# A change to a kernel

A Trainium2 kernel in raw Bass. Each change is traced through the code before it is run; then its result is given, and at the end why.

## The inputs

From the reference program:

~~~python
D_MODEL = 1024
BATCH = 1
SEQ = 256
DEPTH = 1
MLA_HEADS = 8
MLA_Q_RANK = 384
MLA_KV_RANK = 256
MLA_NOPE = 64
MLA_ROPE = 32
MLA_V = 64
MLA_SCALE = 1.0 / math.sqrt(MLA_NOPE + MLA_ROPE)
ROPE_THETA = 10000.0
FOX_HEADS = 8
FOX_DIM = 64
FOX_SCALE = 1.0 / math.sqrt(FOX_DIM)
D_FF = 2816
CONV_WIDTH = 3
BLOCK_Q = 128
EPS = 1e-6
N_ADA = 6
IN_SPLITS = (
    MLA_Q_RANK,
    MLA_KV_RANK,
    MLA_ROPE,
    FOX_HEADS * FOX_DIM,
    FOX_HEADS * FOX_DIM,
    FOX_HEADS * FOX_DIM,
    FOX_HEADS,
    D_MODEL,
    D_MODEL,
)
D_IN = sum(IN_SPLITS)
IN_OFFSETS = tuple(int(v) for v in np.cumsum(IN_SPLITS)[:-1])
D_MIX = D_MODEL
D_CONV = D_MIX // 2
D_ATTN = D_MIX - D_CONV
CONV_GROUPS = 8
HEAD_DIM = 64
V_DIM = 2 * HEAD_DIM
N_HEADS = D_ATTN // V_DIM
Q_WIDTH = N_HEADS * 2 * HEAD_DIM
D_IN_2 = 3 * D_CONV + 2 * Q_WIDTH + N_HEADS * V_DIM
Q_BLOCK = 128
N_EXPERT_GROUPS = 4
EXPERTS_PER_GROUP = 8
TOP_K = 2
D_EXPERT = D_MODEL // 2
_drawn_inputs = setup_inputs
def setup_inputs(seed=0):
    out = dict(first_inputs(seed))
    for name, value in second_inputs(seed + 1).items():
        if name != "x":
            out[name + "_2"] = value
    return out
def setup_inputs(seed=0):
    import zlib
    import numpy as np
    out = dict(_drawn_inputs(seed))
    spreads = {}
    factors = {'q_norm_g': 3.365,
     'kv_norm_g': 2.671,
     'conv_b': 3.641,
     'q_norm_g_2': 2.728,
     'k_norm_g_2': 3.502,
     'lambda_k2_2': 3.998,
     'conv_out_g_2': 11.115,
     'attn_subln_g_2': 12.358,
     'ffn_norm_g_2': 5.17}
    for name, (base, spread) in spreads.items():
        noise = np.random.default_rng([zlib.crc32(name.encode()), seed]).standard_normal(out[name].shape)
        drawn = base * np.exp(spread * noise) if base else spread * noise
        out[name] = __import__('jax').numpy.asarray(drawn.astype(out[name].dtype))
    for name, factor in factors.items():
        out[name] = (out[name] * factor).astype(out[name].dtype)
    return out
~~~

## The kernel

This version passes the check below. Parts that the changes do not touch are left out, as marked.

~~~python
import math
from contextlib import ExitStack
import numpy as np
import concourse.bass as bass
from concourse import mybir
F32 = mybir.dt.float32
F32R = mybir.dt.float32r
I32 = mybir.dt.int32
ALU = mybir.AluOpType
ACT = mybir.ActivationFunctionType
AX_X = mybir.AxisListType.X
P = 128
SEQ = 256
TT = SEQ // P
D = 1024
KD = D // P
# ... lines 17 to 19 left out
HEADS = 8
# ... lines 21 to 23 left out
ATT = HEADS * VDIM
# ... lines 25 to 43 left out
ROW = {}
_at = 0
for _name, _n in (("c", 8), ("b_ada", 48), ("mix_g", 8), ("q_g", 3), ("kv_g", 2), ("ffn_g", 8), ("fin_g", 8),
                  ("attn_g2", 8), ("conv_w2", 12), ("conv_out_g2", 4), ("subln", 1), ("ffn_g2", 8),
                  ("qg2", 1), ("kg2", 1), ("lam", 4)):
    ROW[_name] = _at
    _at += _n
assert _at <= P
ROW["conv_w0"], ROW["conv_w1"], ROW["conv_w2_ff"], ROW["conv_b"] = P, P + 2 * FT, 2 * P, 2 * P + 2 * FT
ROWS_TOTAL = 16 * (13 + 3 + 4 + 4)
# ... lines 54 to 59 stand in the diff
    for _ in range(3):
        e = math.floor(math.log2(rest))
        q = 2.0 ** (e - 7)
        parts.append(math.floor(rest / q) * q)
        rest -= parts[-1]
    return parts + [float(np.float32(rest))]
def build(nc, t, out):
    ctx = ExitStack()
    sems = {}
    def S(name):
        if name not in sems:
            sems[name] = ctx.enter_context(nc.semaphore(name))
        return sems[name]
    def sb(name, shape, dt=F32):
        return ctx.enter_context(nc.sbuf_tensor(name, shape, dt))
    with ctx:
        ps = ctx.enter_context(nc.psum_tensor("ps", [P, 8, 512], F32))
# ... lines 77 to 82 left out
        hH = sb("hH", [P, KD, SEQ], F32R)
        hL = sb("hL", [P, KD, SEQ], F32R)
        aH = sb("aH", [P, 12, SEQ], F32R)
        aL = sb("aL", [P, 12, SEQ], F32R)
        xT = sb("xT", [P, KD, SEQ])
# ... lines 88 to 90 left out
        colT = sb("colT", [P, 3 * P])
        adaT = sb("adaT", [P, 6 * KD])
        cact = sb("cact", [P, KD])
        scale_m = sb("scale_m", [P, KD])
        scale_f = sb("scale_f", [P, KD])
        scale_2 = sb("scale_2", [P, KD])
        r12 = sb("r12", [P, TT])
        ident = sb("ident", [P, P])
# ... lines 99 to 107 left out
        bf_b = sb("bf_b", [P, HEADS])
# ... lines 109 to 143 left out
        prob = wc[:, 0:1152].rearrange("p (b n) -> p b n", b=3)
        pT = wc[:, 1152:1920].rearrange("p (b n) -> p b n", b=2)
# ... lines 146 to 159 left out
        kn = flatE[:, 4096:5120].rearrange("p (t n) -> p t n", t=TT)
# ... lines 161 to 185 left out
        hnH = aH[:, 0:8, :].rearrange("p a b -> p (a b)").rearrange("p (t d) -> p t d", t=TT)
        hnL = aL[:, 0:8, :].rearrange("p a b -> p (a b)").rearrange("p (t d) -> p t d", t=TT)
# ... lines 188 to 197 left out
        def rows_of(w, c0, n, k0=0, kn=None):
            v = w.rearrange("(k p) n -> p k n", p=P)
            return v[:, k0:(kn or v.shape[1] - k0) + k0, c0:c0 + n]
        items = []
        def item(name, kn, n, srcs, per_chunk, acc=None):
            chunks = [(k, min(per_chunk, kn - k)) for k in range(0, kn, per_chunk)] if per_chunk else []
            items.append({"name": name, "kn": kn, "n": n, "srcs": srcs, "chunks": chunks, "acc": acc})
        def ada_item(third, i):
            item(f"ada{third}{i}", 2, 2048, [(0, 2048, rows_of(W["w_ada"], 2048 * third, 2048, 2 * i, 2))], 0)
        o = np.cumsum([0, Q_RANK, KV_RANK + ROPE, 512, 512, 520, 512, 512, 512, 512]).tolist()
        win = {nm: (o[i], o[i + 1] - o[i]) for i, nm in enumerate(["cq", "ckv", "fq", "fk", "fv", "g0", "g1", "g2", "g3"])}
        def in_item(nm, acc):
            c0, n = win[nm]
            item(nm, KD, n, [(0, n, rows_of(W["w_in"], c0, n))], 2, acc)
        def half_item(nm, i, w, kn, n, acc):
            item(f"{nm}{i}", kn, n, [(0, n, rows_of(W[w], n * i, n))], 2, acc)
        for i in range(4):
            ada_item(0, i)
# ... lines 216 to 218 left out
        ada_item(1, 0)
        in_item("fk", 2)
        ada_item(1, 1)
        in_item("fv", 0)
        ada_item(1, 2)
        half_item("uq", 0, "w_uq", 3, 384, 2)
        half_item("uq", 1, "w_uq", 3, 384, 0)
        half_item("ukv", 0, "w_ukv", 2, 512, 2)
        ada_item(1, 3)
# ... lines 228 to 237 stand in the diff
            item(f"up{j}", KD, 512, [(0, 256, rows_of(W["w_up"], 256 * j, 256)),
                                     (256, 256, rows_of(W["w_up"], D_FF + 256 * j, 256))], 2, 2 - 2 * (j % 2))
        def wide_item(nm, w, k0, kn):
            item(nm, kn, D, [(0, D, rows_of(W[w], 0, D, k0, kn))], 1)
# ... lines 242 to 250 left out
        for nm, c, acc in (("q2", 3, 0), ("k2", 4, 2), ("v2", 5, 0), ("xc", 0, 2), ("cg", 2, 0), ("bg", 1, 0)):
            item(nm, KD, 512, [(0, 512, rows_of(W["w_in_2"], 512 * c, 512))], 2, acc)
        wide_item("w2o_attn", "w_out_2", 4, 4)
        wide_item("w2o_conv", "w_out_2", 0, 4)
        IT = {}
        n_chunk = n_ada = 0
        loaded = [0] * SLOTS
        for i, it in enumerate(items):
# ... lines 259 to 262 left out
            n_chunk += len(it["chunks"])
            it["c1"] = n_chunk
            n_ada += not it["chunks"]
            it["ada"] = n_ada
            IT[it["name"]] = it
        base_loaded = list(loaded)
        def slot_view(it):
            return slot(it["slot"])[:, 0:it["kn"] * it["n"]].rearrange("p (k n) -> p k n", n=it["n"])
        def raw_chunk(it, ci):
            k0, kn = it["chunks"][ci]
            return slot(it["slot"])[:, k0 * it["n"]:(k0 + kn) * it["n"]], kn * it["n"]
        GATE_STEPS = [a for a in range(2 * HEADS) if a % 4 != 3]
        def split_gate(split, i):
            if i < 12:
                split(f"g{1 + i // 4}", i % 4, i % 4 + 1)
            else:
                split(f"om{(i - 12) // 2}", i % 2, i % 2 + 1)
# ... lines 280 to 285 left out
        def _(sp):
            for i, it in enumerate(items):
                if i >= RING1:
                    before = items[i - RING1]
                    if before["chunks"]:
# ... lines 291 to 295 left out
            def load_pair(e, wait):
                for part, w in enumerate((w_gate, w_upx, w_downx)):
                    if wait is not None:
                        sp.wait_ge(S("expert_used"), wait + part)
                    for j in range(2):
                        s = 2 * part + j
                        kn = 8 if part < 2 else 4
# ... lines 303 to 308 left out
            for s in (0, 1, 2, 4, 5, 3):
                part, j = divmod(s, 2)
                if s < RING1:
                    last = max((it for it in items if it["slot"] == s), key=lambda it: it["c1"])
                    sp.wait_ge(S("chunk_low"), last["c1"])
# ... lines 314 to 374 left out
        def _(act):
# ... lines 376 to 380 left out
            def split(name, a=0, b=None):
                it = IT[name]
                for ci in range(a, len(it["chunks"]) if b is None else b):
                    c = it["c0"] + ci
                    if ci == 0:
                        act.wait_ge(S(f"slot{it['slot']}_loaded"), it["loaded"])
                    if c >= CHUNKS:
                        act.wait_ge(S("chunk_used"), c - CHUNKS + 1)
                    src, n = raw_chunk(it, ci)
                    nc.scalar.activation(wh[:, c % CHUNKS, 0:n], src, ACT.Copy).then_inc(S("chunk_high"), 1)
            def done(name):
                act.wait_ge(S("chunk_used"), IT[name]["c1"])
# ... lines 393 to 423 left out
            def norm_square(n, k, ready):
                act.wait_ge(S("xT_ready"), ready)
# ... lines 426 to 438 left out
            nc.scalar.activation(cact[:], colT[:, ROW["c"]:ROW["c"] + KD], ACT.Silu).then_inc(S("cact"), 1)
# ... lines 440 to 457 left out
            for i in range(2):
                nc.scalar.activation(fqT[:, 2 * i:2 * i + 2, :].rearrange("p a b -> p (a b)"), ps[:, IT["fq"]["acc"] + i, :],
                                     ACT.Copy, scale=FOX_SCALE).then_inc(S("fq_out"), 1)
# ... lines 461 to 463 left out
            for i in range(2):
                nc.scalar.activation(fkT[:, 2 * i:2 * i + 2, :].rearrange("p a b -> p (a b)"), ps[:, IT["fk"]["acc"] + i, :],
                                     ACT.Copy).then_inc(S("fk_out"), 1)
# ... lines 467 to 469 left out
            for j in range(5):
                act.wait_ge(S("lat_turned"), j // 2 + 1)
                g = colT[:, ROW["q_g"] + j:ROW["q_g"] + j + 1]
                nc.scalar.activation(aH[:, j, :], ps[:, 4 + j // 2, 256 * (j % 2):256 * (j % 2) + 256], ACT.Copy, scale=g)\
# ... lines 474 to 480 left out
            def uq_out(i):
                for tt in range(TT):
                    nc.scalar.activation(q_tok[:, tt, 4 * i:4 * i + 4, :].rearrange("p h n -> p (h n)"),
                                         ps[:, IT[f"uq{i}"]["acc"] + tt, 0:384], ACT.Copy).then_inc(S("uq_out"), 1)
            def ukv_out(i):
                for tt in range(TT):
                    kv = ps[:, IT[f"ukv{i}"]["acc"] + tt, :].rearrange("p (h n) -> p h n", h=4)
                    nc.scalar.activation(k_tok[:, tt, 4 * i:4 * i + 4, 0:NOPE], kv[:, :, 0:NOPE], ACT.Copy)\
                        .then_inc(S("ukv_out"), 1)
                    nc.scalar.activation(v_tok[:, tt, 256 * i:256 * i + 256].rearrange("p (h n) -> p h n", h=4),
                                         kv[:, :, NOPE:NOPE + VDIM], ACT.Copy).then_inc(S("ukv_out"), 1)
# ... lines 492 to 501 left out
            def gate_out(j):
# ... lines 503 to 505 left out
                for i in range(2):
                    nc.scalar.activation(sig[:, 4 * j + 2 * i:4 * j + 2 * i + 2, :].rearrange("p a b -> p (a b)"),
                                         ps[:, IT[f"g{j}"]["acc"] + i, :], ACT.Copy).then_inc(S("gate_out"), 1)
            split("g1", 0, 2)
            gate_out(0)
            for i in range(4):
                act.wait_ge(S("k_turned"), i + 1)
                nc.scalar.activation(kT[0:QK, 2 * i:2 * i + 2, :].rearrange("p a b -> p (a b)"), ps[0:QK, 6 + i % 2, :],
                                     ACT.Copy).then_inc(S("kT_out"), 1)
            def exps(a):
                act.wait_ge(S("att_max"), a + 1)
                for tt, (c0, n) in enumerate(((0, P), (P, 2 * P))):
                    v = prob[:, a % 3, c0:c0 + n]
                    nc.scalar.activation(v, v, ACT.Exp, bias=nmax[:, a % 3, tt:tt + 1],
                                         accum_out=rsum[:, a % 3, tt:tt + 1]).then_inc(S("att_exp"), 1)
            def turn_out(a):
# ... lines 522 to 531 stand in the diff
            for a in range(N1):
                if a + 1 < N1:
                    exps(a + 1)
                if a in GATE_STEPS:
                    split_gate(split, GATE_STEPS.index(a) + CHUNKS - 1)
                turn_out(a)
                if a in GATE_STEPS and GATE_STEPS.index(a) % 4 == 3:
                    gate_out(1 + GATE_STEPS.index(a) // 4)
                if a >= 2 and a % 2 == 0:
                    o_high(a // 2 - 1)
            split("om1", 1)
            o_high(HEADS - 1)
            for i in range(2):
                split(f"of{i}")
# ... lines 546 to 550 left out
            for m in range(KD):
                act.wait_ge(S("y_ready"), m // 2 + 1)
                nc.scalar.activation(hH[:, m, :], yF[:, m, :], ACT.Copy).then_inc(S("y_high"), 1)
            split("wo1")
            split("up0", 0, 3)
            norm_squares(1)
            split("up0", 3)
            norm_high(1, adaT[:, SH_F:SH_F + KD])
            def conv_first(j):
# ... lines 560 to 562 left out
                for m in range(4):
                    tile = 2 * j + m if m < 2 else FT + 2 * j + m - 2
                    nc.scalar.activation(conv[:, j % 2, m, :], ps[:, IT[f"up{j}"]["acc"] + m // 2, 256 * (m % 2):256 * (m % 2) + 256],
                                         ACT.Identity, scale=colT[:, ROW["conv_w2_ff"] + tile:ROW["conv_w2_ff"] + tile + 1],
                                         bias=colT[:, ROW["conv_b"] + tile:ROW["conv_b"] + tile + 1]).then_inc(S("conv_1"), 1)
# ... lines 568 to 571 left out
            def ff_high(j):
                act.wait_ge(S("act_f"), j + 1)
                if j >= UP_A:
                    act.wait_ge(S("chunk_used"), IT["dn2"]["c1"])
                k = 2 * j if j < UP_A else 2 * (j - UP_A)
                nc.scalar.activation(aH[:, k:k + 2, :], actF[:, j % 2], ACT.Copy).then_inc(S("ff_high"), 1)
# ... lines 578 to 598 left out
            for k in range(KD):
                norm_square(2, k, XT_BASE[2] + k + 1)
                nc.scalar.activation(n_t[:, k, :], xT[:, k, :], ACT.Square,
                                     scale=colT[:, ROW["fin_g"] + k:ROW["fin_g"] + k + 1]).then_inc(S("norm_sq"), 1)
# ... lines 603 to 616 left out
            for tt in range(TT):
                nc.scalar.activation(v2[:, tt, :], ps[:, IT["v2"]["acc"] + tt, :], ACT.Copy).then_inc(S("v2_out"), 1)
# ... lines 619 to 622 left out
            for i in range(2):
                nc.scalar.activation(cz[:, 2 * i:2 * i + 2, :].rearrange("p a b -> p (a b)"), ps[:, IT["xc"]["acc"] + i, :],
                                     ACT.Copy).then_inc(S("xc_out"), 1)
            for i in range(2):
                act.wait_ge(S("k2_turned"), i + 1)
                nc.scalar.activation(kT2[:, 2 * i:2 * i + 2, :].rearrange("p a b -> p (a b)"), ps[:, 6 + i, :], ACT.Copy,
                                     scale=colT[:, ROW["kg2"]:ROW["kg2"] + 1]).then_inc(S("kT2_out"), 1)
            N2 = 2 * N_HEADS2
            def turn_out2(h):
# ... lines 632 to 634 left out
                nc.scalar.activation(pT[:, h % 2, :], ps[:, 4 + h % 2, 0:3 * P], ACT.Copy).then_inc(S("diff_pT"), 1)
            w2c = ROW["conv_w2"]
            exps(N1)
            for st in range(N2):
# ... lines 639 to 646 left out
                if st == 4:
                    act.wait_ge(S("cg_out"), 2)
                    for m in range(4):
                        nc.scalar.activation(cy[:, m, :], cz[:, m, :], ACT.Copy, scale=colT[:, w2c + 8 + m:w2c + 9 + m])\
# ... lines 651 to 656 left out
            for i in range(2):
                act.wait_ge(S("o2_turned"), i + 1)
                nc.scalar.activation(aH[:, 4 + 2 * i:6 + 2 * i, :].rearrange("p a b -> p (a b)"), ps[:, 4 + i, :], ACT.Copy,
# ... lines 660 to 662 left out
            nc.scalar.activation(aH[:, 0:4, :], mixF, ACT.Copy).then_inc(S("mix_high"), 1)
            split("w2o_conv", 2)
            norm_squares(4)
            for i in range(4):
                act.wait_ge(S("hn_turned"), i + 1)
                nc.scalar.activation(hnH[:, i // 2, 512 * (i % 2):512 * (i % 2) + 512], ps[:, 4 + i % 2, :], ACT.Copy)\
                    .then_inc(S("hn_high"), 1)
            for i in range(4):
                act.wait_ge(S("res_turned"), i + 1)
                nc.scalar.activation(y_acc[:, i // 2, 512 * (i % 2):512 * (i % 2) + 512], ps[:, i, :], ACT.Copy)\
# ... lines 673 to 677 left out
            def gather_out(first, count):
                for i in range(4):
                    act.wait_ge(S("gathered"), count + i)
                    nc.scalar.activation(xg[:, 2 * i:2 * i + 2, :].rearrange("p a b -> p (a b)"), ps[:, 6 + i % 2, :], ACT.Copy)\
                        .then_inc(S("xg_out"), 1)
            act.wait_ge(S("npass_ready"), 1)
            n = act.value_load(npass[0:1, 0:1], min_val=1, max_val=SEQ // CAP)
            with act.Fori(0, n) as p:
                gather_out(True, p * (4 * TURNS + 4) + 1)
                with act.Fori(0, TURNS) as g:
                    turn = p * TURNS + g
                    act.wait_ge(S("put_turned"), turn + 1)
                    nc.scalar.activation(putT.rearrange("p a b -> p (a b)"), ps[:, 5, :], ACT.Copy).then_inc(S("putT_out"), 1)
                    for r in range(2):
# ... lines 692 to 696 left out
                        nc.scalar.activation(eactT.rearrange("p a b -> p (a b)"), ps[:, 2, :], ACT.Copy).then_inc(S("e_actT"), 1)
                        act.wait_ge(S("expert_used"), turn * 6 + 3 * r + 3)
                        nc.scalar.activation(eout, ps[:, 3:5, :].rearrange("p a b -> p (a b)"), ACT.Copy)\
                            .then_inc(S("e_out"), 1)
        @block.tensor
# ... lines 702 to 708 stand in the diff
                main = n if n > 520 else min(n, 512)
                k0, kn = it["chunks"][ci]
                c = it["c0"] + ci
# ... lines 712 to 717 stand in the diff
                    if by_token:
                        for tt in range(TT):
                            ts = slice(tt * P, tt * P + P)
                            o_ = ps[:, b0 + tt, 0:main]
                            mm(o_, xh[:, k, ts], h[:, 0:main], st, False)
                            mm(o_, xl[:, k, ts], h[:, 0:main], False, False)
                            ins = mm(o_, xh[:, k, ts], l[:, 0:main], False, sp_)
                            if n > main:
                                o_ = ps[:, 4, tt * (n - main):(tt + 1) * (n - main)]
                                mm(o_, xh[:, k, ts], h[:, main:n], st and tt == 0, False)
                                mm(o_, xl[:, k, ts], h[:, main:n], False, False)
                                ins = mm(o_, xh[:, k, ts], l[:, main:n], False, sp_)
                    else:
                        for m in range(n // P):
                            cs = slice(m * P, m * P + P)
                            o_ = ps[:, b0 + m // 2, 256 * (m % 2):256 * (m % 2) + 256]
                            mm(o_, h[:, cs], xh[:, k, :], st and m % 2 == 0, False)
                            mm(o_, h[:, cs], xl[:, k, :], False, False)
# ... lines 736 to 745 stand in the diff
                w = slot_view(it)
                for kk in range(2):
                    k = 2 * i + kk
                    for q in range(4):
                        ins = mm(ps[32 * q:32 * q + 1, 7, :], cact[:, k:k + 1], w[:, kk, 512 * q:512 * q + 512],
                                 k == 0, k == KD - 1)
                ins.then_inc(S("ada_used"), 1)
            def ada_turn(third):
                pe.wait_ge(S("ada_row"), third + 1)
                for s in range(4):
                    ins = nc.tensor.transpose(ps[:, 6, s * P:s * P + P], ada_rows[third][:, s * P:s * P + P], ident[:])
                ins.then_inc(S("ada_turned"), 1)
            def norm_sums(n, bank):
                for k in range(KD):
                    pe.wait_ge(S("norm_sq"), SQ_BASE[n] + (2 * k + 1 if n == 2 else k + 1))
                    ins = mm(ps[:, bank, 0:SEQ], ones, n_sq[:, k, :], k == 0, k == KD - 1)
                    if n == 2:
                        pe.wait_ge(S("norm_sq"), SQ_BASE[n] + 2 * k + 2)
                        ins = mm(ps[:, bank, SEQ:2 * SEQ], ones, n_t[:, k, :], False, k == KD - 1)
                ins.then_inc(S("norm_sum"), 1)
            def norm_spread(ready, count, src, bank, c0=0):
                pe.wait_ge(S(ready), count)
                for tt in range(TT):
                    ins = mm(ps[:, bank, c0 + tt * P:c0 + tt * P + P], src[:, tt:tt + 1].to_broadcast([P, P]), ident[:],
# ... lines 770 to 773 left out
            for i in range(3):
                ins = nc.tensor.transpose(ps[:, 0, i * P:i * P + P], rows[:, i, :], ident[:])
            ins.then_inc(S("rows_turned"), 1)
            pe.wait_ge(S("x_loaded"), 16)
            for i in range(4):
                for kk in range(2):
                    for tt in range(TT):
                        k = 2 * i + kk
                        ins = nc.tensor.transpose(ps[:, 1 + i, 256 * kk + P * tt:256 * kk + P * tt + P],
                                                  x_tok[:, tt, k * P:k * P + P], ident[:])
# ... lines 784 to 788 left out
            for i in range(4):
                ada_part(0, i)
            ada_turn(0)
            linear("cq", hH, hL, True, ready=("norm_in", [IN_BASE[0] + k + 1 for k in range(KD)]))
# ... lines 793 to 796 left out
            ada_part(1, 0)
# ... lines 798 to 805 left out
            for j in range(5):
                for tt in range(TT):
                    src = cqkv[:, tt, j * P:j * P + P]
                    ins = nc.tensor.transpose(ps[:, 4 + j // 2, 256 * (j % 2) + P * tt:256 * (j % 2) + P * tt + P], src, ident[:])
# ... lines 810 to 820 left out
            linear("uq0", aH, aL, True)
            pe.wait_ge(S("fv_out"), 2)
            linear("uq1", aH, aL, True)
            pe.wait_ge(S("uq_out"), 2)
            linear("ukv0", aH[:, 3:5], aL[:, 3:5], True)
            ada_part(1, 3)
            pe.wait_ge(S("uq_out"), 4)
            linear("ukv1", aH[:, 3:5], aL[:, 3:5], True)
            pe.wait_ge(S("ukv_out"), 4)
            pe.wait_ge(S("f_out"), 2)
            for ci in range(4):
                if ci == 1:
                    ada_turn(1)
                chunk("g0", ci, hH, hL, False)
            pe.wait_ge(S("rope_done"), 1)
            for i in range(4):
                for src, bank, sem, free in ((q_tok, 4, "q_turned", "qT_out"), (k_tok, 6, "k_turned", "kT_out")):
                    if i >= 2:
                        pe.wait_ge(S(free), i - 1)
                    elif bank == 6 and i == 0:
                        pe.wait_ge(S("ada_cols"), 2)
                    for hh in range(2):
                        for tt in range(TT):
                            c0 = 256 * hh + P * tt
                            ins = nc.tensor.transpose(ps[0:QK, bank + i % 2, c0:c0 + P], src[:, tt, 2 * i + hh, :], ident[:])
                    ins.then_inc(S(sem), 1)
            def scores(a):
                if a >= 2:
                    pe.wait_ge(S("att_in"), a - 1)
                h = a % HEADS
                for tt, (c0, n) in enumerate(((0, P), (P, 2 * P))):
                    o_ = ps[:, 2 + a % 2, c0:c0 + n]
                    qs = slice(tt * P, tt * P + P)
                    if a < HEADS:
                        r = slice(64 * (h % 2), 64 * (h % 2) + 64)
                        mm(o_, fqT[r, h // 2, qs], fkT[r, h // 2, 0:n], tt == 0, False)
                        ins = mm(o_, ident[0:HEADS, h:h + 1].to_broadcast([HEADS, P]), nFT[:, 0:n], False, True)
                    else:
                        ins = mm(o_, qT[0:QK, h, qs], kT[0:QK, h, 0:n], tt == 0, True)
# ... lines 860 to 869 stand in the diff
                j = a // 2
                if a % 2 == 0 and j >= 2:
                    pe.wait_ge(S("o_low"), j - 1)
# ... lines 873 to 880 stand in the diff
            pe.wait_ge(S("qT_out"), 4)
            pe.wait_ge(S("kT_out"), 4)
            pe.wait_ge(S("ukv_out"), 8)
            scores(0)
            scores(1)
            for a in range(N1):
                if a + 2 < N1:
                    scores(a + 2)
                if a in GATE_STEPS:
                    i = GATE_STEPS.index(a)
                    if i and i % 4 == 0:
                        pe.wait_ge(S("gate_out"), 2 * (i // 4) + 2)
                    chunk(f"g{1 + i // 4}", i % 4, hH, hL, False)
# ... lines 894 to 916 stand in the diff
            norm_spread("norm_rstd", 2, rstd, 5)
            for j in range(UP_A):
                if j >= 2:
                    pe.wait_ge(S("act_f"), j - 1)
                linear(f"up{j}", hH, hL, False, ready=("norm_in", [IN_BASE[1] + k + 1 for k in range(KD)]) if j == 0 else None)
            for i in range(3):
                pe.wait_ge(S("ff_low"), 2 * i + 2)
                linear(f"dn{i}", aH[:, 4 * i:4 * i + 4], aL[:, 4 * i:4 * i + 4], False, 4, i == 0, False)
# ... lines 925 to 927 left out
            for i in range(3, 6):
                pe.wait_ge(S("ff_low"), min(2 * i + 2, 11))
                k = 4 * (i - 3)
                linear(f"dn{i}", aH[:, k:k + 4], aL[:, k:k + 4], False, 4, False, i == 5)
# ... lines 932 to 934 left out
            norm_spread("norm_r12", 1, r12, 3, SEQ)
            linear("q2", hH, hL, True, ready=("norm_in", [IN_BASE[3] + k + 1 for k in range(KD)]))
# ... lines 937 to 945 left out
            for src, bank, ready, sem in ((qn, 4, "qn", "q2_turned"), (kn, 6, "kn", "k2_turned")):
                pe.wait_ge(S(ready), 1)
                for i in range(2):
                    for hh in range(2):
                        for tt in range(TT):
                            h = 2 * i + hh
                            ins = nc.tensor.transpose(ps[:, bank + i, 256 * hh + P * tt:256 * hh + P * tt + P],
                                                      src[:, tt, h * P:h * P + P], ident[:])
                    ins.then_inc(S(sem), 1)
            def scores2(a):
# ... lines 956 to 959 left out
                for tt, (c0, n) in enumerate(((0, P), (P, 2 * P))):
                    ins = mm(ps[:, 2 + a % 2, c0:c0 + n], qT2[r, h, tt * P:tt * P + P], kT2[r, h, 0:n], tt == 0, True)
                ins.then_inc(S("att_logits"), 1)
            def turn2(h):
# ... lines 964 to 966 left out
                for i, c0 in enumerate((0, P, 2 * P)):
                    ins = nc.tensor.transpose(ps[:, 4 + h % 2, i * P:i * P + P], prob[:, (N1 + 2 * h) % 3, c0:c0 + P], ident[:])
                ins.then_inc(S("diff_turned"), 1)
            def values2(h):
# ... lines 971 to 976 left out
                mm(ps[:, 6 + h % 2, P:2 * P], pT[:, h % 2, 2 * P:3 * P], v2[:, 1, vs], False, True).then_inc(S("diff_pv"), 1)
# ... lines 978 to 1127 left out
        def _(dve):
# ... lines 1129 to 1134 left out
            def split(name, a=0, b=None):
                it = IT[name]
                for ci in range(a, len(it["chunks"]) if b is None else b):
                    c = it["c0"] + ci
                    dve.wait_ge(S("chunk_high"), c + 1)
                    src, n = raw_chunk(it, ci)
                    V.tensor_tensor(wl[:, c % CHUNKS, 0:n], src, wh[:, c % CHUNKS, 0:n].bitcast(F32), ALU.subtract)\
                        .then_inc(S("chunk_low"), 1)
            def done(name):
                dve.wait_ge(S("chunk_used"), IT[name]["c1"])
            def mean_sq(dst, src, width, sem):
                V.tensor_scalar(dst, src, 1.0 / width, EPS, ALU.mult, ALU.add).then_inc(S(sem), 1)
            def norm_mean(bank):
                link(V.tensor_tensor(n_diag, ps[:, bank, 0:SEQ].rearrange("p (t n) -> p t n", t=TT),
                                     ident[:].unsqueeze(1).to_broadcast([P, TT, P]), ALU.mult))
                link(V.tensor_reduce(ssq[:, 0:TT], n_diag, AX_X, ALU.add))
                mean_sq(ms[:, 0:TT], ssq[:, 0:TT], D, "norm_ms")
            def norm_apply(n, bc, scale, shift, beside=None):
                def low(k):
                    dve.wait_ge(S("norm_high"), IN_BASE[n] + k + 1)
                    if shift is None:
                        ins = V.tensor_tensor(hL[:, k, :], n_t[:, k, :], hH[:, k, :].bitcast(F32), ALU.subtract)
                    else:
                        ins = V.scalar_tensor_tensor(out=hL[:, k, :], in0=n_t[:, k, :], scalar=shift[:, k:k + 1],
                                                     in1=hH[:, k, :].bitcast(F32), op0=ALU.add, op1=ALU.subtract)
# ... lines 1160 to 1175 left out
            V.tensor_copy(colT[:], ps[:, 0, 0:3 * P]).then_inc(S("cols"), 1)
# ... lines 1177 to 1188 left out
            link(V.tensor_scalar(trig[:, 1], trig[:, 1], magic, None, ALU.add))
            link(V.tensor_scalar(trig[:, 1], trig[:, 1], magic, None, ALU.subtract))
            cur = trig[:, 0]
            for part in two_pi_parts():
                link(V.scalar_tensor_tensor(out=trig[:, 2], in0=trig[:, 1], scalar=-part, in1=cur, op0=ALU.mult, op1=ALU.add))
# ... lines 1194 to 1196 left out
            link(V.tensor_tensor(scale_2[:], colT[:, ROW["fin_g"]:ROW["fin_g"] + KD], colT[:, ROW["attn_g2"]:ROW["attn_g2"] + KD],
                                 ALU.mult))
            dve.wait_ge(S("norm_sum"), 1)
            norm_mean(4)
            dve.wait_ge(S("rope_sin"), 2)
# ... lines 1202 to 1215 stand in the diff
                .then_inc(S("ada_cols"), 1)
            dve.wait_ge(S("ada_cols"), 1)
            dve.wait_ge(S("norm_bc"), 1)
            norm_apply(0, ps[:, 5, 0:SEQ], scale_m, adaT[:, SH_M:SH_M + KD], "cq")
            split("ckv")
            done("cq")
            for tt in range(TT):
                V.tensor_copy(cqkv[:, tt, 0:Q_RANK], ps[:, IT["cq"]["acc"] + tt, 0:Q_RANK]).then_inc(S("lat_copied"), 1)
            split("fq", 0, 2)
            done("ckv")
            for tt in range(TT):
                V.tensor_copy(cqkv[:, tt, Q_RANK:CKQ], ps[:, IT["ckv"]["acc"] + tt, 0:CKQ - Q_RANK]).then_inc(S("lat_copied"), 1)
            split("fq", 2)
            dve.wait_ge(S("lat_sq"), 4)
            link(V.tensor_scalar(ms[:, 0:2], ssq[:, 0:2], 1.0 / Q_RANK, EPS, ALU.mult, ALU.add))
# ... lines 1231 to 1233 left out
            for j, (c0, n) in enumerate(((0, Q_RANK), (Q_RANK, KV_RANK))):
# ... lines 1235 to 1242 left out
            link(V.tensor_tensor(fz[:, 0], ps[:, 4, 0:TT * HEADS].rearrange("p (t h) -> p t h", t=TT),
                                 bf_b[:].unsqueeze(1).to_broadcast([P, TT, HEADS]), ALU.add))
# ... lines 1245 to 1247 left out
            for tt in range(TT):
                V.tensor_copy(fv_tok[:, tt, :], ps[:, IT["fv"]["acc"] + tt, :]).then_inc(S("fv_out"), 1)
            for j in range(5):
                dve.wait_ge(S("lat_high"), min(2 * (j // 2) + 2, 5))
                g = colT[:, ROW["q_g"] + j:ROW["q_g"] + j + 1]
                V.scalar_tensor_tensor(out=aL[:, j, :], in0=ps[:, 4 + j // 2, 256 * (j % 2):256 * (j % 2) + 256], scalar=g,
                                       in1=aH[:, j, :].bitcast(F32), op0=ALU.mult, op1=ALU.subtract).then_inc(S("lat_low"), 1)
            dve.wait_ge(S("fz_ln"), 1)
            V.tensor_tensor(fz[:, 2], fz[:, 0], fz[:, 1], ALU.subtract).then_inc(S("logf"), 1)
            dve.wait_ge(S("f_cum"), 2)
            V.tensor_copy(f_tok[:].rearrange("p t h -> p (t h)"), ps[:, 6, 256:256 + TT * HEADS]).then_inc(S("f_out"), 1)
            V.tensor_scalar(nFT[:], ps[0:HEADS, 5, 0:256], -1.0, None, ALU.mult).then_inc(S("f_out"), 1)
            split("uq1")
# ... lines 1261 to 1266 stand in the diff
            def rope(x1, x2, cos_b, sin_b, tmp_a, tmp_b, last_sem):
                V.tensor_tensor(tmp_a, x2, sin_b, ALU.mult)
                link(V.tensor_tensor(tmp_b, x1, sin_b, ALU.mult))
                V.tensor_tensor(x1, x1, cos_b, ALU.mult)
                link(V.tensor_tensor(x2, x2, cos_b, ALU.mult))
                V.tensor_tensor(x1, x1, tmp_a, ALU.subtract)
                ins = V.tensor_tensor(x2, x2, tmp_b, ALU.add)
# ... lines 1274 to 1282 left out
            for tt in range(TT):
                V.tensor_copy(k_tok[:, tt, :, NOPE:QK], cqkv[:, tt, r0:r0 + ROPE].unsqueeze(1).to_broadcast([P, HEADS, ROPE]))
            dve.wait_ge(S("uq_out"), 4)
            ta = wc[:, 1408:1664].rearrange("p (t h n) -> p t h n", t=TT, h=HEADS)
            tb = wc[:, 1664:1920].rearrange("p (t h n) -> p t h n", t=TT, h=HEADS)
            cos_b = cos_t.unsqueeze(2).to_broadcast([P, TT, HEADS, HALF])
            sin_b = sin_t.unsqueeze(2).to_broadcast([P, TT, HEADS, HALF])
# ... lines 1290 to 1295 left out
            def logits_in(a):
# ... lines 1297 to 1300 left out
                if 3 <= a < 2 * HEADS + 3:
                    dve.wait_ge(S("att_turned"), min(a - 2, 2 * HEADS))
                if a >= 2 * HEADS + 3:
                    dve.wait_ge(S("diff_turned"), (a - 3 - 2 * HEADS) // 2 + 1)
                bank = 2 + a % 2
                src = ps[:, bank, 0:3 * P]
                if a < HEADS:
                    for tt, (c0, n) in enumerate(((0, P), (P, 2 * P))):
                        ins = V.scalar_tensor_tensor(out=prob[:, b, c0:c0 + n], in0=src[:, c0:c0 + n],
                                                     scalar=f_tok[:, tt, a:a + 1], in1=mask[:, c0:c0 + n],
                                                     op0=ALU.add, op1=ALU.add)
                elif a < 2 * HEADS:
                    ins = V.scalar_tensor_tensor(out=prob[:, b, :], in0=src, scalar=MLA_SCALE, in1=mask[:],
                                                 op0=ALU.mult, op1=ALU.add)
                else:
                    ins = V.tensor_tensor(prob[:, b, :], src, mask[:], ALU.add)
                ins.then_inc(S("att_in"), 1)
                dve.wait_ge(S("att_in"), a + 1)
                V.tensor_reduce(nmax[:, b, 0:1], prob[:, b, 0:P], AX_X, ALU.max, negate=True)
                V.tensor_reduce(nmax[:, b, 1:2], prob[:, b, P:3 * P], AX_X, ALU.max, negate=True).then_inc(S("att_max"), 1)
            def norm_p(a):
                b = a % 3
                dve.wait_ge(S("att_exp"), 2 * a + 2)
                link(V.reciprocal(rinv[:, b, :], rsum[:, b, :]))
                V.tensor_scalar(prob[:, b, 0:P], prob[:, b, 0:P], rinv[:, b, 0:1], None, ALU.mult)
                V.tensor_scalar(prob[:, b, P:3 * P], prob[:, b, P:3 * P], rinv[:, b, 1:2], None, ALU.mult)\
# ... lines 1327 to 1333 stand in the diff
            logits_in(0)
            for a in range(N1):
                if a + 1 < N1:
                    logits_in(a + 1)
                if a in GATE_STEPS:
                    split_gate(split, GATE_STEPS.index(a) + CHUNKS - 1)
                norm_p(a)
                if a >= 3 and a % 2 == 1:
# ... lines 1342 to 1347 stand in the diff
                    m = 4 * i + 2 * j
                    dve.wait_ge(S("sig_ready"), i + 1 + (2 if name == "of" else 0))
                    src = ps[:, IT[f"{name}{i}"]["acc"] + j, :].rearrange("p (a b) -> p a b", a=2)
                    if name == "om":
                        V.tensor_tensor(yF[:, m:m + 2, :], sig[:, m:m + 2, :], src, ALU.mult).then_inc(S("om_out"), 1)
                    else:
                        link(V.tensor_tensor(sig[:, 8 + m:10 + m, :], sig[:, 8 + m:10 + m, :], src, ALU.mult))
                        V.tensor_tensor(yF[:, m:m + 2, :], yF[:, m:m + 2, :], sig[:, 8 + m:10 + m, :], ALU.add)\
# ... lines 1356 to 1361 stand in the diff
            split("wo0")
            for i in range(2):
                o_proj("of", i)
# ... lines 1365 to 1374 stand in the diff
                    .then_inc(S(sem), 1)
            for i in range(2):
                done(f"wo{i}")
                for j in range(4):
                    residual(4 * i + j, ps[:, IT[f"wo{i}"]["acc"] + j // 2, 256 * (j % 2):256 * (j % 2) + 256],
# ... lines 1380 to 1388 stand in the diff
            def conv_rest(j):
                dve.wait_ge(S("conv_1"), 4 * j + 4)
                for tap, row in ((1, "conv_w1"), (2, "conv_w0")):
                    for m in range(4):
                        tile = 2 * j + m if m < 2 else FT + 2 * j + m - 2
                        src = ps[:, IT[f"up{j}"]["acc"] + m // 2, 256 * (m % 2):256 * (m % 2) + 256 - tap]
                        v = conv[:, j % 2, m, tap:SEQ]
                        ins = V.scalar_tensor_tensor(out=v, in0=src, scalar=colT[:, ROW[row] + tile:ROW[row] + tile + 1], in1=v,
                                                     op0=ALU.mult, op1=ALU.add)
# ... lines 1398 to 1405 left out
            def ff_low(j):
                dve.wait_ge(S("ff_high"), j + 1)
                k = 2 * j if j < UP_A else 2 * (j - UP_A)
                V.tensor_tensor(aL[:, k:k + 2, :], actF[:, j % 2], aH[:, k:k + 2, :].bitcast(F32), ALU.subtract)\
# ... lines 1410 to 1432 left out
            for m in range(KD):
                residual(m, ps[:, 4 + m // 2, 256 * (m % 2):256 * (m % 2) + 256], adaT[:, G_F + m:G_F + m + 1], "xT_ready")
# ... lines 1435 to 1437 left out
            link(V.tensor_tensor(n_diag, ps[:, 2, SEQ:2 * SEQ].rearrange("p (t n) -> p t n", t=TT),
                                 ident[:].unsqueeze(1).to_broadcast([P, TT, P]), ALU.mult))
            link(V.tensor_reduce(ssq[:, TT:2 * TT], n_diag, AX_X, ALU.add))
# ... lines 1441 to 1448 left out
            for k in range(KD):
                V.scalar_tensor_tensor(out=xT[:, k, :], in0=xT[:, k, :], scalar=colT[:, ROW["fin_g"] + k:ROW["fin_g"] + k + 1],
                                       in1=ps[:, 3, 0:SEQ], op0=ALU.mult, op1=ALU.mult).then_inc(S("xT_ready"), 1)
# ... lines 1452 to 1456 left out
            def tok_out(name, dst):
                done(name)
                for tt in range(TT):
                    V.tensor_copy(dst[:, tt, :], ps[:, IT[name]["acc"] + tt, :]).then_inc(S(f"{name}_out"), 1)
# ... lines 1461 to 1567 left out
            V.tensor_tensor(aL[:, 0:4, :], mixF, aH[:, 0:4, :].bitcast(F32), ALU.subtract).then_inc(S("mix_low"), 1)
# ... lines 1569 to 1578 left out
            for k in range(KD):
                V.scalar_tensor_tensor(out=n_sq[:, k, :], in0=xT[:, k, :], scalar=colT[:, ROW["ffn_g2"] + k:ROW["ffn_g2"] + k + 1],
                                       in1=ps[:, 5, 0:SEQ], op0=ALU.mult, op1=ALU.mult).then_inc(S("norm_in"), 1)
# ... lines 1582 to 1653 left out
            with dve.Fori(0, n) as p:
                with dve.Fori(0, TURNS) as g:
                    turn = p * TURNS + g
                    gidx = p * (TURNS + 1) + g
                    for r in range(2):
# ... lines 1659 to 1667 left out
                        for i in range(4):
# ... lines 1669 to 1672 left out
                            V.tensor_tensor(v, v, ps[:, 6 + i % 2, :], ALU.add).then_inc(S("y_sum"), 1)
                dve.wait_ge(S("gathered"), p * (4 * (TURNS + 1)) + 4 * (TURNS + 1))
                dve.wait_ge(S("put_half"), p * (2 * (TURNS + 1)) + 2 * (TURNS + 1))
                V.tensor_scalar(slot_no[:], slot_no[:], float(CAP), None, ALU.add).then_inc(S("slot_next"), 1)
# ... lines 1677 to 1703 left out
~~~

## The check

Each version is built for the chip and then run in the instruction-level simulator with its race detector on. The run must end, and the outputs must be finite and agree with the reference within bounds. A version can fail by a data race, a semaphore race, a deadlock, NaN or inf, wrong values, a read of memory that it has not written, or a refusal by the build. The simulator fills memory that was never written with NaN and refuses most reads of bytes that still belong to an earlier tile.

## Change 1, to the kernel above

~~~diff
--- before.py
+++ after.py
@@ -54,6 +54,7 @@
 XT_BASE = {0: 0, 1: 4, 2: 4 + KD, 4: 4 + 3 * KD}
 SQ_BASE = {0: 0, 1: KD, 2: 2 * KD, 4: 4 * KD}
 IN_BASE = {0: 0, 1: KD, 3: 2 * KD, 4: 3 * KD}
+ADA_AFTER_GATE = {1: (0,), 2: (1, 2), 3: (3,)}
 SH_M, SC_M, G_M, SH_F, SC_F, G_F = (i * KD for i in range(6))
 def two_pi_parts():
     parts, rest = [], 2 * math.pi
@@ -228,10 +229,11 @@
         half_item("ukv", 1, "w_ukv", 2, 512, 0)
         for i, acc in enumerate((2, 0, 0, 0)):
             in_item(f"g{i}", acc)
-        for i, (nm, w) in enumerate((("om", "w_o_mla"), ("of", "w_o_fox"))):
+            for j in ADA_AFTER_GATE.get(i, ()):
+                ada_item(2, j)
+        for nm, w in (("om", "w_o_mla"), ("of", "w_o_fox")):
             for j in range(2):
                 half_item(nm, j, w, 4, 512, 2 - 2 * j)
-                ada_item(2, 2 * i + j)
         for j in range(2):
             half_item("wo", j, "w_out", KD, 512, 2 - 2 * j)
         def up_item(j):
@@ -522,10 +524,10 @@
                 act.wait_ge(S("att_turned"), a + 1)
                 if a >= 2:
                     act.wait_ge(S("att_pv"), a - 1)
-                nc.scalar.activation(pT[:, a % 2, :], ps[:, 4 + a % 2, 0:3 * P], ACT.Copy).then_inc(S("att_pT"), 1)
+                nc.scalar.activation(pT[:, a % 2, :], ps[:, 4, 0:3 * P], ACT.Copy).then_inc(S("att_pT"), 1)
             def o_high(j):
                 act.wait_ge(S("att_pv"), 2 * j + 2)
-                nc.scalar.activation(aH[:, (j + 4) % 8, :], ps[:, 6 + j % 2, 0:SEQ], ACT.Copy).then_inc(S("o_high"), 1)
+                nc.scalar.activation(aH[:, (j + 4) % 8, :], ps[:, 5 + j % 2, 0:SEQ], ACT.Copy).then_inc(S("o_high"), 1)
             N1 = 2 * HEADS
             split("g1", 2, 3)
             exps(0)
@@ -702,7 +704,7 @@
         def _(pe):
             def mm(o_, l, r, start, stop):
                 return nc.tensor.matmul(o_, l, r, start=start, stop=stop, skip_group_check=True)
-            def chunk(name, ci, xh, xl, by_token, banks=None, first=True, last=True):
+            def chunk(name, ci, xh, xl, by_token, banks=None, first=True, last=True, ready=None):
                 it = IT[name]
                 n = it["n"]
                 b0 = it["acc"] if banks is None else banks
@@ -712,6 +714,8 @@
                 pe.wait_ge(S("chunk_low"), c + 1)
                 for kk in range(kn):
                     k = k0 + kk
+                    if ready is not None:
+                        pe.wait_ge(S(ready[0]), ready[1][k])
                     st, sp_ = first and k == 0, last and k == it["kn"] - 1
                     h = wh[:, c % CHUNKS, kk * n:(kk + 1) * n]
                     l = wl[:, c % CHUNKS, kk * n:(kk + 1) * n]
@@ -736,10 +740,8 @@
                             ins = mm(o_, l[:, cs], xh[:, k, :], False, sp_)
                 ins.then_inc(S("chunk_used"), 1)
             def linear(name, xh, xl, by_token, banks=None, first=True, last=True, ready=None):
-                for ci, (k0, kn) in enumerate(IT[name]["chunks"]):
-                    if ready is not None:
-                        pe.wait_ge(S(ready[0]), ready[1][k0 + kn - 1])
-                    chunk(name, ci, xh, xl, by_token, banks, first, last)
+                for ci in range(len(IT[name]["chunks"])):
+                    chunk(name, ci, xh, xl, by_token, banks, first, last, ready)
             def ada_part(third, i):
                 it = IT[f"ada{third}{i}"]
                 pe.wait_ge(S(f"slot{it['slot']}_loaded"), it["loaded"])
@@ -860,10 +862,10 @@
                 ins.then_inc(S("att_logits"), 1)
             def turn(a):
                 pe.wait_ge(S("att_p"), a + 1)
-                if a >= 2:
-                    pe.wait_ge(S("att_pT"), a - 1)
+                if a >= 1:
+                    pe.wait_ge(S("att_pT"), a)
                 for i, c0 in enumerate((0, P, 2 * P)):
-                    ins = nc.tensor.transpose(ps[:, 4 + a % 2, i * P:i * P + P], prob[:, a % 3, c0:c0 + P], ident[:])
+                    ins = nc.tensor.transpose(ps[:, 4, i * P:i * P + P], prob[:, a % 3, c0:c0 + P], ident[:])
                 ins.then_inc(S("att_turned"), 1)
             def values(a):
                 pe.wait_ge(S("att_pT"), a + 1)
@@ -873,8 +875,8 @@
                 h = a % HEADS
                 v = fv_tok if a < HEADS else v_tok
                 r = slice(64 * (a % 2), 64 * (a % 2) + 64)
-                mm(ps[r, 6 + j % 2, 0:SEQ], v[:, 0, 64 * h:64 * h + 64], pT[:, a % 2, 0:SEQ], True, False)
-                mm(ps[r, 6 + j % 2, P:SEQ], v[:, 1, 64 * h:64 * h + 64], pT[:, a % 2, SEQ:SEQ + P], False, True)\
+                mm(ps[r, 5 + j % 2, 0:SEQ], v[:, 0, 64 * h:64 * h + 64], pT[:, a % 2, 0:SEQ], True, False)
+                mm(ps[r, 5 + j % 2, P:SEQ], v[:, 1, 64 * h:64 * h + 64], pT[:, a % 2, SEQ:SEQ + P], False, True)\
                     .then_inc(S("att_pv"), 1)
             N1 = 2 * HEADS
             pe.wait_ge(S("gate_out"), 2)
@@ -894,23 +896,22 @@
                 turn(a)
                 if a >= 1:
                     values(a - 1)
+                if a in GATE_STEPS and GATE_STEPS.index(a) % 4 == 3:
+                    for j in ADA_AFTER_GATE[1 + GATE_STEPS.index(a) // 4]:
+                        ada_part(2, j)
             values(N1 - 1)
             pe.wait_ge(S("o_low"), HEADS)
             linear("om0", aH, aL, False)
-            ada_part(2, 0)
+            ada_turn(2)
             pe.wait_ge(S("gate_out"), 8)
             linear("om1", aH, aL, False)
-            ada_part(2, 1)
             pe.wait_ge(S("om_out"), 2)
             linear("of0", aH[:, 4:8], aL[:, 4:8], False)
-            ada_part(2, 2)
             pe.wait_ge(S("om_out"), 4)
             linear("of1", aH[:, 4:8], aL[:, 4:8], False)
-            ada_part(2, 3)
             y_low = ("y_low", [1] * 4 + [2] * 4)
             pe.wait_ge(S("y_ready"), 2)
             linear("wo0", hH, hL, False, ready=y_low)
-            ada_turn(2)
             pe.wait_ge(S("y_ready"), 4)
             linear("wo1", hH, hL, False)
             norm_sums(1, 4)
@@ -1202,14 +1203,16 @@
             link(V.tensor_tensor(trig[:, 1], trig[:, 4], trig[:, 4], ALU.mult))
             V.tensor_scalar(trig[:, 4], trig[:, 1], -2.0, 1.0, ALU.mult, ALU.add).then_inc(S("trig"), 1)
             sin_t, cos_t = trig[:, 3], trig[:, 4]
-            def ada_out(third):
+            def ada_row_out(third):
                 dve.wait_ge(S("ada_used"), 4 * third + 4)
                 V.tensor_copy(ada_rows[third], ps[:, 7, :]).then_inc(S("ada_row"), 1)
+            def ada_out(third):
                 dve.wait_ge(S("ada_turned"), third + 1)
                 src = ps[:, 6, :].rearrange("p (s q r) -> p q s r", s=4, q=4)[:, :, :, 0]
                 dst = adaT[:, 16 * third:16 * third + 16].rearrange("p (q s) -> p q s", q=4)
                 b = colT[:, ROW["b_ada"] + 16 * third:ROW["b_ada"] + 16 * third + 16].rearrange("p (q s) -> p q s", q=4)
                 link(V.tensor_tensor(dst, src, b, ALU.add))
+            ada_row_out(0)
             ada_out(0)
             V.scalar_tensor_tensor(out=scale_m[:], in0=adaT[:, SC_M:SC_M + KD], scalar=1.0,
                                    in1=colT[:, ROW["mix_g"]:ROW["mix_g"] + KD], op0=ALU.add, op1=ALU.mult)\
@@ -1261,6 +1264,7 @@
             split("ukv0")
             split("ukv1")
             split("g0", 0, 2)
+            ada_row_out(1)
             ada_out(1)
             V.tensor_copy(lam[:, 4:5], adaT[:, 0:1]).then_inc(S("ada_cols"), 1)
             split("g0", 2)
@@ -1327,7 +1331,7 @@
                     .then_inc(S("att_p"), 1)
             def o_low(j):
                 dve.wait_ge(S("o_high"), j + 1)
-                V.tensor_tensor(aL[:, (j + 4) % 8, :], ps[:, 6 + j % 2, 0:SEQ], aH[:, (j + 4) % 8, :].bitcast(F32),
+                V.tensor_tensor(aL[:, (j + 4) % 8, :], ps[:, 5 + j % 2, 0:SEQ], aH[:, (j + 4) % 8, :].bitcast(F32),
                                 ALU.subtract).then_inc(S("o_low"), 1)
             N1 = 2 * HEADS
             split("g1", 2, 3)
@@ -1342,6 +1346,8 @@
                     o_low((a - 3) // 2)
             split("om1", 1)
             o_low(HEADS - 1)
+            dve.wait_ge(S("att_turned"), 2 * HEADS)
+            ada_row_out(2)
             def o_proj(name, i):
                 done(f"{name}{i}")
                 for j in range(2):
@@ -1356,6 +1362,10 @@
                             .then_inc(S("y_ready"), 1)
             split("of0")
             o_proj("om", 0)
+            ada_out(2)
+            V.scalar_tensor_tensor(out=scale_f[:], in0=adaT[:, SC_F:SC_F + KD], scalar=1.0,
+                                   in1=colT[:, ROW["ffn_g"]:ROW["ffn_g"] + KD], op0=ALU.add, op1=ALU.mult)\
+                .then_inc(S("ada_cols"), 1)
             split("of1")
             o_proj("om", 1)
             dve.wait_ge(S("om_out"), 4)
@@ -1365,10 +1375,6 @@
                 dve.wait_ge(S("y_high"), 4 * i + 4)
                 V.tensor_tensor(hL[:, 4 * i:4 * i + 4, :], yF[:, 4 * i:4 * i + 4, :], hH[:, 4 * i:4 * i + 4, :].bitcast(F32),
                                 ALU.subtract).then_inc(S("y_low"), 1)
-            ada_out(2)
-            V.scalar_tensor_tensor(out=scale_f[:], in0=adaT[:, SC_F:SC_F + KD], scalar=1.0,
-                                   in1=colT[:, ROW["ffn_g"]:ROW["ffn_g"] + KD], op0=ALU.add, op1=ALU.mult)\
-                .then_inc(S("ada_cols"), 1)
             split("wo1")
             def residual(m, src, scale, sem):
                 V.scalar_tensor_tensor(out=xT[:, m, :], in0=src, scalar=scale, in1=xT[:, m, :], op0=ALU.mult, op1=ALU.add)\
@@ -1380,9 +1386,9 @@
                              adaT[:, G_M + 4 * i + j:G_M + 4 * i + j + 1], "xT_ready")
                 if i == 0:
                     split("up0", 0, 3)
-            split("up0", 3)
             dve.wait_ge(S("norm_sum"), 2)
             norm_mean(4)
+            split("up0", 3)
             dve.wait_ge(S("ada_cols"), 3)
             dve.wait_ge(S("norm_bc"), 2)
             norm_apply(1, ps[:, 5, 0:SEQ], scale_f, adaT[:, SH_F:SH_F + KD])
~~~

### Trace

1. Hunks in order.
- `ADA_AFTER_GATE` is a new constant: gate 1 gets ada part 0, gate 2 gets parts 1 and 2, gate 3 gets part 3.
- Item list: `ada20..23` move from behind om/of items to behind g1, g2, g3.
- ACT: `turn_out` always reads bank 4; `o_high` reads bank 5 + j%2.
- PE: `chunk` gets `ready`, waited per k; `linear` passes it on.
- PE: `turn` uses bank 4 only and waits `att_pT` >= a; `values` writes bank 5 + j%2.
- PE: `ada_part(2, j)` runs inside the attention loop (bank 7). `ada_turn(2)` (bank 6) moves to after om0.
- DVE: `ada_out` is split into `ada_row_out` and `ada_out`. `ada_row_out(0)` and `(1)` stay directly before their `ada_out`. `o_low` reads 5 + j%2.
- DVE: `ada_row_out(2)` follows `o_low(7)` and a wait on `att_turned` 16. `ada_out(2)` and `scale_f` follow `o_proj("om", 0)`. `split("up0", 3)` moves behind `norm_mean(4)`.

2. Does PE use the items in list order? `GATE_STEPS` = 0,1,2,4,5,6,8,9,10,12,13,14. Indices 3, 7, 11 are a = 4, 9, 14. Thus PE order is g1[3] and ada20 at a=4, g2[0] at a=5, g2[3] with ada21 and ada22 at a=9, g3[3] and ada23 at a=14, then om0. The item list reads g1, ada20, g2, ada21, ada22, g3, ada23, om0. They agree, and the ada parts keep their relative order for `ada_used`.

3. Can the ring of slots block? Before the loop g1 chunks 0 to 2 are split, and index 0 splits `CHUNKS - 1`, which makes CHUNKS 4. g3[0] (index 8) is split at step index 5, a=6. om0[0] (index 12) is split at a=12, om1[0] at a=14. RING1 is in left-out lines. With 4 slots, g3 reuses ada20's slot (used at PE a=4, before a=6), om0 reuses ada21's (a=9, before a=12), om1 reuses ada22's (a=9, before a=14), and of1 reuses ada23's (a=14). With 3, g3 follows g2, whose last split is at index 4 (a=5), while ada22 follows ada20 (a=4), om0 follows ada22, and of0 follows ada23. With 5, g3 follows g1 and om1 follows ada21. None closes a cycle. An ada item is 2*2048 = 4096 floats, the same as 8*512 for a gate, and the item total is unchanged, so later positions stay put.

4. Bank 4 with one buffer. `turn(a)` waits `att_pT` >= a, so `turn_out(a-1)` has completed its read. At a=0 the earlier reader is the qT copy, closed by `pe.wait_ge(S("qT_out"), 4)`. Deadlock question at a=5: `turn(5)` needs `turn_out(4)`, which needs `att_turned` 5 and `att_pv` 3. The latter is `values(2)`, issued in PE iteration 3. In ACT's iteration 4 `exps(5)` comes first, needing logits from `scores(5)`, issued in PE iteration 3. `gate_out(1)` comes after `turn_out(4)` and needs g1[3], issued before `turn(4)`. At a=15, `turn(15)` needs `turn_out(14)`, which needs `values(12)`, iteration 13. No cycle. pT still has two halves, guarded by `att_pv` a-1.

5. Banks 5 and 6 for values. j=0 writes bank 5: earlier users were the q transposes (closed by `qT_out` 4) and the nFT read (closed by `f_out` 2). j=1 writes bank 6: k transposes there are closed by `kT_out` 4. j=2 waits `o_low` 1, so bank 5's DVE read is complete, and ACT's read precedes it because `o_low` waits `o_high`. j=7 waits `o_low` 6, i.e. `o_low(5)`, the last reader of bank 6. Writer 5+j%2, ACT reader and DVE reader all match. Neither bank meets turn's bank 4.

6. Does anything disturb bank 7 between ada20 at a=4 and the row copy? Gates g1..g3 have acc 0 (banks 0, 1), scores 2 and 3, turn 4, values 5 and 6. The k transposes that used bank 7 were evacuated before `scores(0)`. The Trainium skill's PSUM page says `first_mm` clears bits over the bank and the written quadrant; each q has its own quadrant (32q), and start is only at k==0. So k=1..7 accumulate across the loop undisturbed. The full-bank copy also reads rows other than 0, 32, 64, 96. `ada_row_out(0)` already reads all of bank 7, and in those rows only later k transposes wrote, so those bytes are written; only `[..., 0]` of each 32 is kept.

7. Row copy and turn. DVE waits `ada_used` 12, met by PE after a=14. Before that it does `split("om1", 1)`, whose ACT side waits for the use of g3[3], at a=14 too. PE then does om0 (already split) and `ada_turn(2)` waiting `ada_row` 3. DVE reaches it without needing om0. `ada_turn(2)` writes bank 6 after PE's `o_low` 8 wait, so both readers have finished. DVE's `split("of0")` needs om0's chunks used, which are issued before `ada_turn(2)`. Then `ada_out(2)` waits `ada_turned` 3. PE's om1 does not wait on `ada_cols`. No cycle.

8. Where is `ada_rows[2]`? Its definition is left out. If it shares `prob`, the last readers are transposes for a=15, and `dve.wait_ge(S("att_turned"), 2 * HEADS)` closes that; pT is closed through `o_high` 8, which needed `att_pv` 16. If it shared `yF`, `o_proj("om", 0)` would write it after `done("om0")` and a `sig_ready` wait, with `ada_turn(2)` still reading.

9. `adaT` columns 32 to 47 are written earlier. `link` sits between the add and the `scale_f` read. `ada_cols` still goes 1, 2, 3, all from DVE. G_M columns 16 to 23 used by the residual are from third 1. Bank 6 is next written by dn0 (banks 4 to 7), behind `ff_low`, far behind `ada_out(2)` on DVE. Bank 4 in `norm_sums(1, 4)` was last read by `turn_out(15)`, before `values(15)`.

10. Per-k `ready`. Lists have 8 entries and kn is 8 for cq, wo0, up0, q2. For k=0 the wait is base+1, for k=7 base+8. Whether each `norm_in` step belongs to one `low(k)` is on left-out lines, but `low` runs per k in order on DVE and the even entries follow the same numbering. For y_low, k 0..3 need 1 and 4..7 need 2, matching `hL[:, 4i:4i+4]`.

11. `split("up0", 3)` after `norm_mean(4)`. ACT's order is split 0..3, `norm_squares(1)`, split 3, `norm_high`. The sums need only squares, and ACT's fourth split needs only wo1's last chunk used, before `norm_sums`. DVE reaching `norm_ms` earlier only relaxes what waits on it; PE's up0 waits `chunk_low` of chunk 3, supplied before `norm_apply`. Closed.

12. Weighing: bank moves, counts and the queue orders all close. The riskiest new access is the early write of `ada_rows[2]`, guarded against prob by the `att_turned` 16 wait, with its alias to yF unprinted. The ada accumulation in bank 7 across the loop is closed by `5 + j % 2` in `values`. The forecast is a pass, with a data race as the residual risk.

Verdict before the run: it passes the check (chance of passing: 83 in 100).

### Result

The version passed the check.

## Why change 1 passed

A near version failed with a data race:

~~~text
PsumBankConflict: PSUM bank conflict (core 0): PE WRITE(ps) and the earlier Activation READ(ps) both use PSUM bank 6, partitions 0-31, and nothing orders them: the earlier instruction is Activation instruction #129 and engine PE is only synchronized with Activation instructions through #128.
Prior Instruction I-569 : ACT Activation wait:S[att_pv]>=2 out=[dt.float32r@aH_set+1024:[[3072, 128], [1, 256]]] in=[dt.float32@ps_set+3072:[[4096, 128], [1, 256]], 0, 1, 0] func=ActivationFunctionType.Copy  update:S[o_high]++1
[cut]
~~~

From that version to this one:

~~~diff
--- before.py
+++ after.py
@@ -525,10 +525,8 @@
                 if a >= 2:
                     act.wait_ge(S("att_pv"), a - 1)
-                nc.scalar.activation(pT[:, a % 2, :], ps[:, 4 + a % 2, 0:3 * P], ACT.Copy).then_inc(S("att_pT"), 1)
+                nc.scalar.activation(pT[:, a % 2, :], ps[:, 4, 0:3 * P], ACT.Copy).then_inc(S("att_pT"), 1)
             def o_high(j):
                 act.wait_ge(S("att_pv"), 2 * j + 2)
-                if j:
-                    act.wait_ge(S("o_low"), j)
-                nc.scalar.activation(aH[:, (j + 4) % 8, :], ps[:, 6, 256 * (j % 2):256 * (j % 2) + SEQ], ACT.Copy).then_inc(S("o_high"), 1)
+                nc.scalar.activation(aH[:, (j + 4) % 8, :], ps[:, 5 + j % 2, 0:SEQ], ACT.Copy).then_inc(S("o_high"), 1)
             N1 = 2 * HEADS
             split("g1", 2, 3)
@@ -865,8 +863,8 @@
             def turn(a):
                 pe.wait_ge(S("att_p"), a + 1)
-                if a >= 2:
-                    pe.wait_ge(S("att_pT"), a - 1)
+                if a >= 1:
+                    pe.wait_ge(S("att_pT"), a)
                 for i, c0 in enumerate((0, P, 2 * P)):
-                    ins = nc.tensor.transpose(ps[:, 4 + a % 2, i * P:i * P + P], prob[:, a % 3, c0:c0 + P], ident[:])
+                    ins = nc.tensor.transpose(ps[:, 4, i * P:i * P + P], prob[:, a % 3, c0:c0 + P], ident[:])
                 ins.then_inc(S("att_turned"), 1)
             def values(a):
@@ -878,7 +876,6 @@
                 v = fv_tok if a < HEADS else v_tok
                 r = slice(64 * (a % 2), 64 * (a % 2) + 64)
-                c0 = 256 * (j % 2)
-                mm(ps[r, 6, c0:c0 + SEQ], v[:, 0, 64 * h:64 * h + 64], pT[:, a % 2, 0:SEQ], True, False)
-                mm(ps[r, 6, c0 + P:c0 + SEQ], v[:, 1, 64 * h:64 * h + 64], pT[:, a % 2, SEQ:SEQ + P], False, True)\
+                mm(ps[r, 5 + j % 2, 0:SEQ], v[:, 0, 64 * h:64 * h + 64], pT[:, a % 2, 0:SEQ], True, False)
+                mm(ps[r, 5 + j % 2, P:SEQ], v[:, 1, 64 * h:64 * h + 64], pT[:, a % 2, SEQ:SEQ + P], False, True)\
                     .then_inc(S("att_pv"), 1)
             N1 = 2 * HEADS
@@ -1335,5 +1332,5 @@
             def o_low(j):
                 dve.wait_ge(S("o_high"), j + 1)
-                V.tensor_tensor(aL[:, (j + 4) % 8, :], ps[:, 6, 256 * (j % 2):256 * (j % 2) + SEQ], aH[:, (j + 4) % 8, :].bitcast(F32),
+                V.tensor_tensor(aL[:, (j + 4) % 8, :], ps[:, 5 + j % 2, 0:SEQ], aH[:, (j + 4) % 8, :].bitcast(F32),
                                 ALU.subtract).then_inc(S("o_low"), 1)
             N1 = 2 * HEADS
~~~

The easiest place to break was the pair of banks for the attention values. `values(2)` and `values(3)` (j=1) have no `o_low` wait, because the guard is `if a % 2 == 0 and j >= 2`. `values(2)` can therefore overlap the reads of j=0's result. The change keeps them apart with `ps[r, 5 + j % 2, 0:SEQ]`: j=0 in bank 5, j=1 in bank 6. At j=2 the wait for `o_low` 1 covers the DVE read, which itself follows `o_high` 1. Bank 5 is free because `turn` now uses bank 4 only, guarded by `pe.wait_ge(S("att_pT"), a)`.

The near version put both in bank 6 at column `256 * (j % 2)`. I-569 waits `att_pv` 2, writes `aH` at 1024 (index 4) and reads `ps` at 3072 (bank 6, column 0), so it is `o_high(0)`. The PE write is likely the first matmul of `values(2)`. It waits `att_pT` 3, given by `turn_out(2)`, which stands directly before `o_high(0)` on ACT. That fits "synchronized with Activation instructions through #128", with #129 unordered. Disjoint columns do not help. The rule is the PSUM page's, confirmed by the message: two engines may not touch one bank and 32-partition quadrant at once.

On a chip. No chip run of this version is shown, and a pass in the simulator leaves that open.

The trace in hindsight. The forecast was right. Step 5 decided it: writer and both readers use 5 + j%2, j=2 waits `o_low` 1, and j=7 waits `o_low` 6, the read of j=5 in bank 6. It did not spell out that j=1 has no `o_low` wait and is safe only by its separate bank. Step 4's order for bank 4 also holds on recount. Step 3 tried guessed values for the unprinted `RING1`. Step 8 left open where `ada_rows[2]` lies and whether it shares `yF`, and step 10 rested on unprinted `norm_in` lines. The pass shows no fault from these in the simulator, and it does not print the placements.

To carry over. When double-buffered PSUM results are repacked, check that the buffer written without a reader's wait lies in another bank than the one still being read. Different columns of one bank do not separate two engines.
